# A change to a kernel

A Trainium2 kernel in Tile for eight cores. Each change is traced through the code before it is run; then its result is given, and at the end why.

## The inputs

From the reference program:

~~~python
D_MODEL = 1024
BATCH = 1
SEQ = 512
DEPTH = 2
GRID_W = 64
CTX_LEN = 256
HEAD_DIM = 64
NORM_EPS = 1e-6
POOL_WIDTH = D_MODEL // 4
POOL_WINDOWS = (2, 4, 8, 16)
POOL_GROUP = POOL_WIDTH // 4
GLA_WIDTH = D_MODEL // 4
GLA_DK = 64
GLA_DV = 64
GLA_HEADS = GLA_WIDTH // GLA_DV
GLA_GATE_RANK = 16
GLA_GATE_NORM = 16.0
GLA_CHUNK = 64
ATTN_WIDTH = D_MODEL // 2
ATTN_Q_HEADS = ATTN_WIDTH // HEAD_DIM
ATTN_KV_HEADS = ATTN_Q_HEADS // 4
ATTN_KV_WIDTH = ATTN_KV_HEADS * HEAD_DIM
Q_BLOCK = 128
ROPE_THETA = 10000.0
MLP_HIDDEN = 4 * D_MODEL
IN_SIZES = (POOL_WIDTH,
            GLA_HEADS * GLA_DK, GLA_HEADS * GLA_DK,
            GLA_WIDTH, GLA_WIDTH,
            GLA_GATE_RANK, GLA_GATE_RANK,
            ATTN_WIDTH, ATTN_KV_WIDTH, ATTN_KV_WIDTH)
IN_WIDTH = sum(IN_SIZES)
MIX_WIDTH = POOL_WIDTH + GLA_WIDTH + ATTN_WIDTH
kernel_name = "hybrid_pool_gla_gqa_prefix_dit"
_drawn_inputs = setup_float32
def setup_float32(seed: int = 0) -> dict:
    key = jax.random.key(0)
    ks = jax.random.split(key, 20)
    D = D_MODEL
    nrm = lambda k, shape, scale: jax.random.normal(k, shape, jnp.float32) * scale
    return {
        "x": nrm(ks[0], (BATCH, SEQ, D), 1.0),
        "c": nrm(ks[1], (BATCH, D), 1.0),
        "ctx": nrm(ks[2], (BATCH, CTX_LEN, D), 1.0),
        "c_ctx": nrm(ks[3], (D,), 1.0),
        "w_mod": nrm(ks[4], (DEPTH, D, 6 * D), 0.5 * D ** -0.5),
        "b_mod": nrm(ks[5], (DEPTH, 6 * D), 0.01),
        "g_mix": 1.0 + nrm(ks[6], (DEPTH, D), 0.05),
        "w_in": nrm(ks[7], (DEPTH, D, IN_WIDTH), D ** -0.5),
        "w_pool": nrm(ks[8], (DEPTH, 4, POOL_GROUP, POOL_GROUP), POOL_GROUP ** -0.5),
        "s_pool": 1.0 + nrm(ks[9], (DEPTH, POOL_WIDTH), 0.1),
        "w_gate": nrm(ks[10], (DEPTH, 2, GLA_GATE_RANK, GLA_HEADS * GLA_DK), GLA_GATE_RANK ** -0.5),
        "b_gate": nrm(ks[11], (DEPTH, 2, GLA_HEADS * GLA_DK), 0.1),
        "g_gla": 1.0 + nrm(ks[12], (DEPTH, GLA_DV), 0.05),
        "g_q": 1.0 + nrm(ks[13], (DEPTH, HEAD_DIM), 0.05),
        "g_k": 1.0 + nrm(ks[14], (DEPTH, HEAD_DIM), 0.05),
        "w_out": nrm(ks[15], (DEPTH, MIX_WIDTH, D), MIX_WIDTH ** -0.5),
        "g_mlp": 1.0 + nrm(ks[16], (DEPTH, D), 0.05),
        "w_up": nrm(ks[17], (DEPTH, D, MLP_HIDDEN), D ** -0.5),
        "w_down": nrm(ks[18], (DEPTH, MLP_HIDDEN, D), MLP_HIDDEN ** -0.5),
        "g_final": 1.0 + nrm(ks[19], (D,), 0.05),
    }
def setup_float32(seed=0):
    import zlib
    import numpy as np
    out = dict(_drawn_inputs(seed))
    spreads = {}
    factors = {'ctx': 2.845,
     'g_mix': 3.336,
     's_pool': 3.017,
     'b_gate': 8.0,
     'g_gla': 8.0,
     'g_q': 8.0,
     'g_k': 8.0,
     'g_mlp': 3.409}
    for name, (base, spread) in spreads.items():
        noise = np.random.default_rng([zlib.crc32(name.encode()), seed]).standard_normal(out[name].shape)
        drawn = base * np.exp(spread * noise) if base else spread * noise
        out[name] = __import__('jax').numpy.asarray(drawn.astype(out[name].dtype))
    for name, factor in factors.items():
        out[name] = (out[name] * factor).astype(out[name].dtype)
    return out
def setup_inputs():
    return {k: jnp.asarray(v).astype(jnp.bfloat16) for k, v in setup_float32(0).items()}
~~~

## The kernel

This version passes the check below. Parts that the changes do not touch are left out, as marked.

~~~python
import math
import numpy as np
from concourse import mybir
import concourse.bass as bass
RG = [list(range(8))]
F32, F16, BF16 = mybir.dt.float32, mybir.dt.float16, mybir.dt.bfloat16
U16 = mybir.dt.uint16
ACTF = mybir.ActivationFunctionType
ALU = mybir.AluOpType
AX = mybir.AxisListType
CORES = ("core_a", "core_b", "hbm")
SC = 16.0
EPS = 1e-6
def input_shard_spec():
    return {
        "x": (None, None, CORES),
        "ctx": (None, None, CORES),
        "b_mod": (None, None),
        "g_mix": (None, CORES),
        "g_mlp": (None, CORES),
        "g_final": (CORES,),
        "s_pool": (None, CORES),
# ... lines 23 to 53 left out
    same = (jj // 64) == (ii // 64)
    jc, ic = jj % 64, ii % 64
    trif = same * ((jc <= ic) * 1.0 - (jc <= 31))
    trib = same * ((jc <= 31) * 1.0 - (jc < ic))
    ch = (jj // 64) == np.arange(2)[None]
    g4 = np.concatenate([ch * (jc <= 31), ch * (jc > 31)], 1)
# ... lines 60 to 63 left out
def kernel(tc, ins, outs):
    nc = tc.nc
    V, S, T, G, Y = nc.vector, nc.scalar, nc.tensor, nc.gpsimd, nc.sync
# ... lines 67 to 70 left out
    LAT, CTX = (0, 512), (512, 256)
    HA, HB = (0, 256), (256, 256)
    with tc.sbuf_pool(name="cst", bufs=1) as cp, tc.sbuf_pool(name="wk", bufs=1) as wk, \
            tc.psum_pool(name="pm", bufs=2) as pm:
        def ct(name, shape, dt=F32):
            return cp.tile(shape, dt, name=name)
        def st(name, shape, dt=F32, bufs=1, tag=None):
            return wk.tile(shape, dt, name=name, tag=tag or name, bufs=bufs)
        def ps(name, tag, shape=(128, 512), dt=F32):
            return pm.tile(list(shape), dt, name=name, tag=tag)
# ... lines 81 to 86 left out
        wu, wd = {}, {}
        wg = ct("wg", [32, 2, 128], BF16)
        bg = ct("bg", [1, 2, 4, 128], BF16)
# ... lines 90 to 95 left out
        def load_wm(q, l, j, hold=None):
            wm[l, j] = st(f"wm{l}{j}", [128, 8, 128], BF16, bufs=4, tag="wm")
            if hold is not None:
                G.tensor_copy(wm[l, j][0:1, 0, 0:1], hold)
            q.dma_start(out=wm[l, j][:], in_=wmr[l][:, j, :, bass.ds(pid * 128, 128)])
# ... lines 101 to 111 left out
        def load_wo(q, l, hold):
            for lo, w, base in ((0, 32, 0), (32, 32, 256), (64, 64, 512)):
                G.tensor_copy(wo[l][lo:lo + 1, 0, 0:1], hold)
                q.dma_start(out=wo[l][lo:lo + w], in_=ins["w_out"][l, base:base + 8 * w, :].rearrange("(r p) c -> p r c", p=w))
        def load_ud(q, l, hold=None):
            wu[l] = st(f"wu{l}", [128, 8, 512], BF16, tag="wu")
            wd[l] = st(f"wd{l}", [128, 4, 1024], BF16, tag="wd")
            if hold is not None:
                G.tensor_copy(wu[l][0:1, 0, 0:1], hold)
                G.tensor_copy(wd[l][0:1, 0, 0:1], hold)
            q.dma_start(out=wu[l][:], in_=ins["w_up"][l].rearrange("(k p) c -> p k c", p=128))
            q.dma_start(out=wd[l][:], in_=ins["w_down"][l].rearrange("(k p) c -> p k c", p=128))
# ... lines 124 to 126 left out
        S.dma_start(out=cc[8:16, :], in_=ins["c_ctx"].rearrange("(k p) -> k p", p=128))
        S.dma_start(out=ri[:], in_=tb["ri"][:, :])
        load_wm(Y, 0, 1)
        load_wm(Y, 0, 0)
        S.dma_start(out=xin[:, 4:6, :], in_=ins["ctx"][0].rearrange("(t p) f -> p t f", p=128))
        S.dma_start(out=xin[:, 0:4, :], in_=ins["x"][0].rearrange("(t p) f -> p t f", p=128))
# ... lines 133 to 146 left out
        trif, trib, g4 = ri[:, 256:384], ri[:, 384:512], ri[:, 512:516]
        idb = ct("idb", [128, 128], BF16)
        V.tensor_copy(idb[:], idf)
        ones16 = ct("ones16", [1, 128], BF16)
# ... lines 151 to 159 left out
        def cconst(name, val):
            t = ct(name, [128, 1], F32)
            V.memset(t[:], val)
            return t
        c_eps, c_ln16, c_nln16, c_nln8 = (cconst("c_eps", EPS), cconst("c_ln16", math.log(SC)),
                                          cconst("c_nln16", -math.log(SC)), cconst("c_nln8", -math.log(8.0)))
# ... lines 166 to 171 left out
        QT = ct("QT", [65, 768], F16)
        KT = ct("KT", [65, 768], F16)
# ... lines 174 to 176 left out
        U = [ct(f"u{i}", [128, 768], F16) for i in range(4)]
        u4, u1, u2, u3 = U
        qh, kh, kT = ct("qh", [128, 768], BF16), ct("kh", [128, 768], BF16), ct("kT", [128, 768], BF16)
        A = ct("A", [128, 6, 64], BF16)
        T2 = ct("T2", [128, 12, 64], BF16)
        a1, a2 = ct("a1", [128, 12], F32), ct("a2", [128, 12], F32)
# ... lines 183 to 185 left out
        V.tensor_scalar(out=ex[:], in0=cc[:], scalar1=-80.0, scalar2=None, op0=ALU.max)
# ... lines 187 to 190 left out
        V.tensor_tensor(out=sil[:], in0=ex[:], in1=cc[:], op=ALU.mult)
# ... lines 192 to 204 left out
        V.tensor_scalar(out=gxs[:].rearrange("p a b -> p (a b)"), in0=vT[:, 12:16], scalar1=1.0 / SC, scalar2=None, op0=ALU.mult)
# ... lines 206 to 216 left out
        isc = lambda grp: 1 if grp[0] >= 512 else 0
        def put_ss(dst, src):
            d = dst.bitcast(BF16).rearrange("p (t z) -> p t z", z=2)
            V.tensor_copy(d[:, :, 0], src)
            V.tensor_tensor(out=d[:, :, 1], in0=src, in1=d[:, :, 0], op=ALU.subtract)
# ... lines 222 to 233 left out
        def open_collective(dsts, n):
            co[0] = tc.collective(replica_groups=RG, shared_outs=[d[:] for d in dsts], sems=n)
            co[1], co[2] = co[0].__enter__(), 0
        def close_collective():
            co[0].__exit__(None, None, None)
        def send(dst, src, repeat=None, rearrange=None):
            sem = co[1].sems[co[2]]
            co[2] += 1
            kw = dict(repeat=repeat) if repeat else dict(rearrange=rearrange)
            co[1].remote_dma_broadcast_einops(dst, src, remote_sem=sem, **kw)
            co[1].wait_inc(sem, 16, acquire=[dst])
        AGP = "R p f -> S p R f"
        A2AP = "R p S f -> S p R f"
        def rstats(ssv, nt, scale, odt):
            ms = st("ms", [128, 4], bufs=2)
            V.tensor_reduce(out=ms[:, 0:nt], in_=ssv.rearrange("p r (t z) -> p t r z", z=2), axis=AX.XY, op=ALU.add)
            ln = st("lnms", [128, 4], bufs=2)
            S.activation(ln[:, 0:nt], ms[:, 0:nt], ACTF.Ln, bias=c_eps[:], scale=scale)
            r = st("rt%d" % (odt == F16), [128, 4], odt, bufs=2)
            S.activation(r[:, 0:nt], ln[:, 0:nt], ACTF.Exp, bias=c_ln16[:], scale=-0.5)
            return ln, r
        def rpipe(xg, grp):
# ... lines 256 to 269 left out
            return rB, stdr
        def shiftw(shc, w, name, mts=(0, 1, 2, 3), sw=None, mid=None):
            sw = sw or st(name, [2, 512], F16)
            n, m0 = len(mts), mts[0]
            pw = ps("pshw", "g")
            for mt in mts:
                for k in range(8):
                    T.matmul(pw[:, 2 * mt:2 * mt + 2], lhsT=w[:, k, mt * 128:(mt + 1) * 128], rhs=shc[:, k, :], start=k == 0, stop=k == 7)
            col = st("shcol", [128, 8], F16, bufs=2)
            V.tensor_copy(col[:, 2 * m0:2 * (m0 + n)], pw[:, 2 * m0:2 * (m0 + n)])
            if mid:
                mid()
            pr_ = ps("pshr", "g")
            for mt in mts:
                T.matmul(pr_[0:2, mt * 128:(mt + 1) * 128], lhsT=col[:, 2 * mt:2 * mt + 2], rhs=idf, start=True, stop=True)
            V.tensor_copy(sw[:, m0 * 128:(m0 + n) * 128], pr_[0:2, m0 * 128:(m0 + n) * 128])
            return sw
        def prefix(l, grp, xg, shw):
            c0, w = grp
            ps_ = {}
            def product(mt):
                p = ps_[mt] = ps("pin", "a" if mt % 2 else "m")
                for k in range(8):
                    T.matmul(p[:, 0:w], lhsT=wi[l][:, k, mt * 128:(mt + 1) * 128], rhs=xg[:, k, 0:w], start=k == 0, stop=False)
            def shifted(mt):
                p = ps_[mt]
                T.matmul(p[:, 0:w], lhsT=shw[-1][:, mt * 128:(mt + 1) * 128], rhs=stdr[:], start=False, stop=True)
                V.tensor_tensor(out=U[mt][:, c0:c0 + w], in0=p[:, 0:w], in1=rB[:], op=ALU.mult)
            product(0)
            if l == 0:
                yield
                rB, stdr = rpipe(xg, grp)
                product(1)
            else:
                product(1)
                rB, stdr = rpipe(xg, grp)
            yield
            if l == 0:
                product(2)
                yield
                product(3)
                yield
                for mt in range(4):
                    shifted(mt)
                return
            product(2)
            yield
            shifted(0)
            product(3)
            shifted(1)
            shifted(2)
            shifted(3)
        def gla(l, grp, kvp, needq, mixt):
            c0, w = grp
            t0, nt = c0 // 128, w // 128
            cs = slice(c0, c0 + w)
            x = "C" if c0 >= 512 else "L"
            pz = ps("pz", "g")
            T.matmul(pz[:, 0:w], lhsT=ones16[:], rhs=bg[:, l].rearrange("o r c -> o (r c)")[:, 0:w], start=True, stop=False)
            for t in range(nt):
                T.matmul(pz[:, t * 128:(t + 1) * 128], lhsT=u4[0:32, c0 + t * 128:c0 + (t + 1) * 128], rhs=wg[:, l, :],
                         start=False, stop=t == nt - 1)
            za = st("za" + x, [128, w])
            S.activation(za[:], pz[:, 0:w], ACTF.Abs)
            S.activation(za[:], za[:], ACTF.Exp, scale=-1.0)
            S.activation(za[:], za[:], ACTF.Ln, bias=1.0)
            la = st("la" + x, [128, w], F16)
            V.scalar_tensor_tensor(out=la[:], in0=pz[:, 0:w], scalar=0.0, in1=za[:], op0=ALU.min, op1=ALU.subtract)
            yield
            pD = ps("pD", "g")
            for t in range(nt):
                o = slice(t * 128, (t + 1) * 128)
                lf, lb = la[:, t * 128:t * 128 + 64], la[:, t * 128 + 64:t * 128 + 128]
                T.matmul(pD[f, o], lhsT=lf, rhs=trif, start=True, stop=True)
                T.matmul(pD[b, o], lhsT=lb, rhs=trib, start=True, stop=True)
            Dc = st("za" + x, [128, w])
            V.tensor_scalar(out=Dc[:], in0=pD[:, 0:w], scalar1=1280.0, scalar2=-1280.0, op0=ALU.min, op1=ALU.max)
            Ek = st("Ek" + x, [128, w], BF16)
            S.activation(Ek[:], Dc[:], ACTF.Exp, scale=-1.0 / 16)
            V.tensor_tensor(out=kh[f, cs], in0=u1[64:128, cs], in1=Ek[f, :], op=ALU.mult)
            V.tensor_tensor(out=kh[b, cs], in0=u1[64:128, cs], in1=Ek[b, :], op=ALU.mult)
            if needq:
                Eq = st("Eq" + x, [128, w], BF16)
                S.activation(Eq[:], Dc[:], ACTF.Exp, bias=c_nln8[:], scale=1.0 / 16)
                V.tensor_tensor(out=qh[f, cs], in0=u1[0:64, cs], in1=Eq[f, :], op=ALU.mult)
                V.tensor_tensor(out=qh[b, cs], in0=u1[0:64, cs], in1=Eq[b, :], op=ALU.mult)
            yield
            pkG = ps("pkG", "g")
            pk = pkG[:, 0:256].bitcast(BF16)
            for t in range(nt):
                T.transpose(pk[:, t * 128:(t + 1) * 128], kh[:, c0 + t * 128:c0 + (t + 1) * 128], idb[:])
            for t in range(nt):
                T.matmul(pkG[:, 256 + t * 4:260 + t * 4], lhsT=la[:, t * 128:(t + 1) * 128], rhs=g4, start=True, stop=True)
            S.copy(kT[:, cs], pk[:, 0:w])
            pGv = pkG[:, 256:256 + 4 * nt].rearrange("p (t a c) -> p t a c", a=2, c=2)
            for i, a in enumerate((a1, a2)):
                V.tensor_copy(a[:, 2 * t0:2 * (t0 + nt)].rearrange("p (t c) -> p t c", c=2), pGv[:, :, i, :])
            g12 = st("g12" + x, [128, 12])
            if c0 >= 512:
                es = slice(1, 4)
                V.tensor_tensor(out=g12[f, es], in0=a1[f, 9:12], in1=a2[f, 8:11], op=ALU.add)
                V.tensor_tensor(out=g12[b, es], in0=a2[b, 10:7:-1], in1=a1[b, 11:8:-1], op=ALU.add)
            else:
                es = slice(4, 12)
                V.tensor_tensor(out=g12[f, 4:5], in0=a1[f, 0:1], in1=a2[f, 11:12], op=ALU.add)
                V.tensor_tensor(out=g12[f, 5:12], in0=a1[f, 1:8], in1=a2[f, 0:7], op=ALU.add)
                V.tensor_tensor(out=g12[b, 4:12], in0=a2[b, 7::-1], in1=a1[b, 8:0:-1], op=ALU.add)
            S.activation(gam[:, es], g12[:, es], ACTF.Exp, scale=1.0 / 16)
            e1 = 4 if x == "C" else 12
            if needq:
                gB = st("gB" + x, [128, 32, e1])
                V.tensor_copy(gB[:], gam[:, 0:e1].unsqueeze(1).to_broadcast([128, 32, e1]))
            yield
            if needq:
                pA, pAb = ps("pAf", "g"), ps("pAb", "g")
                for t in range(nt):
                    for par in range(2):
                        c = slice(c0 + (2 * t + par) * 64, c0 + (2 * t + par) * 64 + 64)
                        o = slice(par * 64, par * 64 + 64)
                        T.matmul(pA[o, t * 64:t * 64 + 64], lhsT=kh[f, c], rhs=qh[f, c], start=True, stop=True)
                        T.matmul(pAb[o, t * 64:t * 64 + 64], lhsT=kh[b, c], rhs=qh[b, c], start=True, stop=True)
                na, a0 = nt * 64, t0 * 64
                S.copy(Af[:, a0:a0 + na], pA[:, 0:na])
                V.copy_predicated(Af[:, a0:a0 + na], mask[:].rearrange("p t i -> p (t i)")[:, 0:na], pAb[:, 0:na])
            for ctxpart in ((True, False) if x == "C" and l == 0 else (False,)):
                ne = 4 if ctxpart else 12
                for t in range(t0, t0 + nt):
                    for i in range(2):
                        kvv = kvp[i][:, 384:512] if ctxpart else kvp[i][:, 0:384]
                        kvv = kvv.rearrange("p (d e) -> p e d", e=ne)
                        vs = vz[:, t, :, i * 32:(i + 1) * 32]
                        ef = 2 * t + 5 if t < 4 else 2 * t - 7
                        eb = 11 - 2 * t
                        kf, kb = kT[:, t * 128:t * 128 + 64], kT[:, t * 128 + 64:t * 128 + 128]
                        if ef + 1 < ne:
                            T.matmul(kvv[f, ef:ef + 2, :], lhsT=kf, rhs=vs, start=True, stop=True)
                        else:
                            T.matmul(kvv[f, ef:ef + 1, :], lhsT=kf, rhs=vs[:, 0:1, :], start=True, stop=True)
                        if eb + 1 < ne:
                            T.matmul(kvv[b, eb:eb + 2, :], lhsT=kb, rhs=vs[:, ::-1, :], start=True, stop=True)
                        else:
                            T.matmul(kvv[b, eb:eb + 1, :], lhsT=kb, rhs=vs[:, 1:2, :], start=True, stop=True)
            yield
            if not needq:
                return
            Ts = st("Ts" + x, [128, 2, 32 * e1])
            for i in range(2):
                V.tensor_tensor_scan(out=Ts[:, i, :], data0=kvp[i][:, 384:512] if x == "C" else kvp[i][:, 0:384],
                                     data1=gB[:].rearrange("p d e -> p (d e)"), initial=0.0, op0=ALU.add, op1=ALU.mult)
            Tsv = Ts[:].rearrange("p h (d e) -> p e h d", e=e1)
            T2v = T2[:].rearrange("p c (h d) -> p c h d", h=2)
            if x == "C":
                V.tensor_copy(T2v[f, 8:12], Tsv[f, 0:4])
                V.tensor_copy(T2v[b, 8:12], Tsv[b, 3::-1])
            else:
                V.tensor_copy(T2v[f, 0:8], Tsv[f, 4:12])
                S.copy(T2v[b, 0:8], Tsv[b, 11:3:-1])
            yield
            po = ps("po", "g")
            T.matmul(po[0:64, 0:w], lhsT=zero16[:], rhs=bg[:, l].rearrange("o r c -> o (r c)")[:, 0:w], start=True, stop=False)
            cr = range(c0 // 64, (c0 + w) // 64)
            for c in cr:
                os_ = slice(c * 64 - c0, c * 64 - c0 + 64)
                T.matmul(po[0:64, os_], lhsT=vz[:, c // 2, c % 2, :], rhs=A[:, c // 2, :], start=False, stop=False)
            for c in cr:
                os_ = slice(c * 64 - c0, c * 64 - c0 + 64)
                T.matmul(po[0:64, os_], lhsT=T2[:, c, :], rhs=qh[:, c * 64:c * 64 + 64], start=False, stop=c == cr[-1])
            yield
            o2 = st("o2" + x, [64, w], BF16)
            S.activation(o2[:], po[0:64, 0:w], ACTF.Square)
            T.matmul(po[64:96, 0:w], lhsT=oneb[0:64, 0:32], rhs=o2[:], start=True, stop=True)
            rs = st("rs" + x, [64, w])
            o = slice(32, 64)
            S.activation(rs[o, :], po[64:96, 0:w], ACTF.Ln, bias=c_eps[64:96], scale=1.0 / 64)
            S.activation(rs[o, :], rs[o, :], ACTF.Exp, scale=-0.5)
            yield
            V.scalar_tensor_tensor(out=rs[o, :], in0=rs[o, :], scalar=gglf(l), in1=sws[x][o, :], op0=ALU.mult, op1=ALU.mult)
            for m0, mt in mixt:
                n = mt.shape[1]
                V.tensor_tensor(out=mt[o, :], in0=po[0:32, m0 - c0:m0 - c0 + n], in1=rs[o, m0 - c0:m0 - c0 + n], op=ALU.mult)
            yield
        def values(l, grp):
            c0, w = grp
            t0, nt = c0 // 128, w // 128
            pv = ps("pv", "m", (128, 512), F16)
            for t in range(nt):
                T.transpose(pv[:, t * 128:(t + 1) * 128], u3[:, c0 + t * 128:c0 + (t + 1) * 128], idf)
            pvv = pv[:, 0:w].rearrange("p (t c) -> p t c", c=128)
            ts = slice(t0, t0 + nt)
            V.tensor_copy(vz[f, ts, 0, :], pvv[f, :, 64:128])
            V.tensor_copy(vz[b, ts, 1, :], pvv[b, :, 64:128])
            S.copy(va[:, ts, 0:64], pvv[:, :, 0:64])
        sws = {}
        def gate(l, grp):
            c0, w = grp
            cs = slice(c0, c0 + w)
            sw = st("sw" + ("C" if c0 >= 512 else "L"), [64, w])
            o = slice(32, 64)
            G.tensor_scalar(out=sw[o, :], in0=u4[o, cs], scalar1=-80.0, scalar2=None, op0=ALU.max)
            S.activation(sw[o, :], sw[o, :], ACTF.Exp, scale=-1.0)
            S.activation(sw[o, :], sw[o, :], ACTF.Ln, bias=1.0)
            S.activation(sw[o, :], sw[o, :], ACTF.Exp, scale=-1.0)
            G.tensor_tensor(out=sw[o, :], in0=u4[o, cs], in1=sw[o, :], op=ALU.mult)
            sws["C" if c0 >= 512 else "L"] = sw
        def qk_prep(l, grp, needq):
            c0, w = grp
            cs = slice(c0, c0 + w)
            x = "C" if c0 >= 512 else "L"
            qk2 = st("qk2" + x, [128, w], BF16)
            S.activation(qk2[:], u2[:, cs], ACTF.Square)
            pss = ps("pss", "a")
            T.matmul(pss[:, 0:w], lhsT=oneb[:], rhs=qk2[:], start=True, stop=True)
            rq = st("rq" + x, [128, w])
            S.activation(rq[:], pss[:, 0:w], ACTF.Ln, bias=c_eps[:], scale=1.0 / 64)
            S.activation(rq[:], rq[:], ACTF.Exp, scale=-0.5)
            tc_ = st("tc" + x, [128, w], F16)
            if c0 < 512:
                V.tensor_tensor(out=tc_[:], in0=u2[:, cs], in1=ctab[l][:, 0, cs], op=ALU.mult)
                ts = st("ts", [128, w], F16)
                V.tensor_tensor(out=ts[:], in0=u2[:, cs], in1=ctab[l][:, 1, cs], op=ALU.mult)
                prt = ps("prt", "a")
                T.matmul(prt[:, 0:w], lhsT=idf, rhs=tc_[:], start=True, stop=False)
                T.matmul(prt[:, 0:w], lhsT=rot, rhs=ts[:], start=False, stop=True)
                src = prt[:, 0:w]
            else:
                V.tensor_scalar(out=tc_[:], in0=u2[:, cs], scalar1=gqk(l), scalar2=None, op0=ALU.mult)
                src = tc_[:]
            V.tensor_tensor(out=KT[0:64, cs], in0=src[64:128, :], in1=rq[64:128, :], op=ALU.mult)
            if needq:
                V.tensor_tensor(out=QT[0:64, cs], in0=src[0:64, :], in1=rq[0:64, :], op=ALU.mult)
        def attend_max(l, grp):
            c0, w = grp
            isctx = c0 >= 512
            mx = st("mx", [128, 2, 2], bufs=2)
            for t in range(2):
                q = QT[0:64, c0 + t * 128:c0 + (t + 1) * 128]
                pc = ps("psc", "m")
                T.matmul(pc[:, 0:256], lhsT=q, rhs=KT[0:64, 512:768], start=True, stop=True)
                V.reduce_max(mx[:, t, 0:1], pc[:, 0:256], axis=AX.X)
                if not isctx:
                    pl = ps("psl", "m")
                    T.matmul(pl[:], lhsT=q, rhs=KT[0:64, 0:512], start=True, stop=True)
                    V.reduce_max(mx[:, t, 1:2], pl[:], axis=AX.X)
            if not isctx:
                V.tensor_tensor(out=mx[:, :, 0], in0=mx[:, :, 0], in1=mx[:, :, 1], op=ALU.max)
            mxh = st("mxh", [128, 2], F16, bufs=2)
            V.tensor_scalar(out=mxh[:], in0=mx[:, :, 0], scalar1=-1.0 / 64, scalar2=None, op0=ALU.mult)
            yield
            pmx = ps("pmx", "m")
            for t in range(2):
                T.matmul(pmx[64:65, t * 128:(t + 1) * 128], lhsT=mxh[:, t:t + 1], rhs=idf, start=True, stop=True)
            V.tensor_copy(QT[64:65, c0:c0 + 256], pmx[64:65, 0:256])
        def attend_pv(l, grp, mixt):
            c0, w = grp
            isctx = c0 >= 512
            pO = ps("pO", "m" if isctx else "kv")
            kts = ((4, 5),) if isctx else ((4, 5), (0, 1), (2, 3))
            prs = []
            def pv(pair, pr_):
                for i, kt in enumerate(pair):
                    T.matmul(pO[:, 0:256], lhsT=va[:, kt, :], rhs=pr_[:, i * 256:(i + 1) * 256], start=kt == 4, stop=kt == kts[-1][1])
            def scores(pair):
                pst = ps("pst", "a")
                for i, kt in enumerate(pair):
                    T.matmul(pst[:, i * 256:(i + 1) * 256], lhsT=KT[0:65, kt * 128:(kt + 1) * 128], rhs=QT[0:65, c0:c0 + 256], start=True, stop=True)
                pr_ = st("prob", [128, 512], F16, bufs=3)
                S.activation(pr_[:], pst[:], ACTF.Exp, scale=0.125)
                prs.append((pair, pr_))
            for pair in kts[0:2]:
                scores(pair)
            yield
            pv(*prs[0])
            for pair in kts[2:]:
                scores(pair)
            for pr_ in prs[1:]:
                pv(*pr_)
            yield
            rec = st("rec", [128, 256])
            S.activation(rec[b, :], pO[b, 0:256], ACTF.Ln)
            S.activation(rec[b, :], rec[b, :], ACTF.Exp, scale=-1.0)
            V.tensor_tensor(out=mixt[b, :], in0=pO[f, 0:256], in1=rec[b, :], op=ALU.mult)
        def pool_mix(l, grp, mixt):
            c0, w = grp
            t0, nt = c0 // 128, w // 128
            ppw = ps("ppw", "m")
            for t in range(nt):
                T.matmul(ppw[:, t * 32:(t + 1) * 32], lhsT=u4[64:128, c0 + t * 128:c0 + (t + 1) * 128], rhs=wp[64:128, l, :], start=True, stop=True)
            pw = st("pw", [128, nt, 32], F16, bufs=2)
            S.copy(pw[:].rearrange("p t d -> p (t d)"), ppw[:, 0:nt * 32])
            py = ps("py", "m")
            for t in range(nt):
                srcs = [(t, 2 if t == 0 else (4 if t == nt - 1 else 3))]
                if t > 0:
                    srcs.append((t - 1, 0))
                if t < nt - 1:
                    srcs.append((t + 1, 1))
                for i, (s_, bi) in enumerate(srcs):
                    T.matmul(py[0:32, t * 128:(t + 1) * 128], lhsT=pw[:, s_, :], rhs=band[:, bi, :], start=i == 0, stop=i == len(srcs) - 1)
            for m0, mt in mixt:
                n = mt.shape[1]
                S.activation(mt[0:32, :], py[0:32, m0 - c0:m0 - c0 + n], ACTF.Copy, scale=spf(l))
        def outproj(l, grp, mg, X):
            c0, w = grp
            p = ps("pwo", "g")
            for k in range(8):
                T.matmul(p[:, 0:w], lhsT=wo[l][:, k, :], rhs=mg[:, k, :], start=k == 0, stop=k == 7)
            X2 = st("X2", [128, w], bufs=3)
            V.scalar_tensor_tensor(out=X2[:], in0=p[:, 0:w], scalar=mods[:, l, 2, isc(grp):isc(grp) + 1], in1=X, op0=ALU.mult, op1=ALU.add)
            return X2
        def mlp(l, g, xg2, shw2):
            grp = GR[g]
            c0, w = grp
            hid = st("hid", [128, 4, w], BF16, bufs=2)
            pus = {}
            def up(m):
                p = pus[m] = ps("pu", "a" if m % 2 else "m")
                for k in range(8):
                    T.matmul(p[:, 0:w], lhsT=wu[l][:, k, m * 128:(m + 1) * 128], rhs=xg2[:, k, 0:w], start=k == 0, stop=False)
            def act(m):
                p = pus[m]
                T.matmul(p[:, 0:w], lhsT=shw2[:, m * 128:(m + 1) * 128], rhs=stdr[:], start=False, stop=True)
                rl_ = st("relu", [128, w], bufs=2)
                S.activation(rl_[:], p[:, 0:w], ACTF.Relu)
                V.scalar_tensor_tensor(out=hid[:, m, :], in0=p[:, 0:w], scalar=0.0, in1=rl_[:], op0=ALU.max, op1=ALU.mult)
            up(0)
            yield
            up(1)
            rB, stdr = rpipe(xg2, grp)
            yield
            up(2)
            act(0)
            yield
            up(3)
            act(1)
            yield
            act(2)
            act(3)
            r2g[g] = st("r2g", [128, w], bufs=3)
            V.scalar_tensor_tensor(out=r2g[g][:], in0=rB[:], scalar=mods[:, l, 5, isc(grp):isc(grp) + 1], in1=rB[:], op0=ALU.mult, op1=ALU.mult)
            yield
            hp[g] = st("hp", [128, 8, w], BF16)
            pds = {}
            def down(m, ks):
                if m not in pds:
                    pds[m] = ps("pd", "a" if m % 2 else "m")
                for k in ks:
                    T.matmul(pds[m][:, 0:w], lhsT=wd[l][:, k, m * 128:(m + 1) * 128], rhs=hid[:, k, :], start=k == 0, stop=k == 3)
                if 3 in ks:
                    if m % 2:
                        V.tensor_copy(hp[g][:, m, :], pds[m][:, 0:w])
                    else:
                        S.copy(hp[g][:, m, :], pds[m][:, 0:w])
            down(0, (0, 1, 2))
            down(1, (0, 1, 2))
            yield
            down(0, (3,))
            down(2, (0, 1, 2))
            down(1, (3,))
            down(3, (0, 1, 2))
            down(2, (3,))
            down(3, (3,))
            yield
            for m in range(4, 8):
                down(m, (0, 1, 2, 3))
                yield
# ... lines 635 to 643 left out
        def rx(name, w, dt=F16, bufs=1, tag=None):
            return st(name, [128, 8, w], dt, bufs=bufs, tag=tag)
        GR = {"C": CTX, "A": HA, "B": HB}
        xg0 = {"C": rx("xg0C", 260, tag="xgC"), "L": rx("xg0L", 520, tag="xgL")}
        xg1 = {g: rx("xg1" + g, 260) for g in "CAB"}
        mg0 = {g: rx("mg0" + g, 256, tag="mg" + g) for g in "CAB"}
        xm0 = {g: rx("xm0" + g, 260, tag="xm" + g) for g in "CAB"}
        hr0 = {g: rx("hr0" + g, 256, BF16, tag="hr" + g) for g in "CAB"}
        shc = {(l, j): rx(f"shc{l}{j}", 2) for l in range(2) for j in (0, 3)}
        open_collective([*xg0.values(), *xg1.values(), *mg0.values(), *xm0.values(), *hr0.values(), *shc.values()], 18)
        ET = mybir.EngineType
        MAN = {ET.PE, ET.DVE, ET.Activation, ET.Pool}
        do_mod(0, (1,))
        def send_shift(l, j):
            s = st("shs", [128, 2], F16, bufs=2)
            V.tensor_copy(s[:], mods[:, l, j, :])
            send(shc[l, j][:], s[:], repeat=AGP)
        px = [ps("px", "m", (128, 512), BF16) for _ in range(2)]
        X = {}
# ... lines 663 to 665 left out
        for i, (g, grp) in enumerate((("C", CTX), ("L", LAT))):
# ... lines 667 to 677 left out
        XL = st("X0L", [128, 512])
# ... lines 679 to 700 left out
        def rope_table(l):
            c = st("ctab", [128, 2, 512], F16)
            G.tensor_scalar(out=c[:], in0=cossin[:], scalar1=gqk(l), scalar2=None, op0=ALU.mult)
            return c
        ctab = {0: rope_table(0)}
        kv_of = {}
        def kv_tiles(l):
            kvp = [ps("kv0", "kv"), ps("kv1", "kv")]
            for i in range(2):
                V.memset(kvp[i][:, 0:384].rearrange("p (d e) -> p e d", e=12)[:, 0, :], 0.0)
                if l == 0:
                    V.memset(kvp[i][:, 384:512].rearrange("p (d e) -> p e d", e=4)[:, 0, :], 0.0)
            return kvp
        def run(*gens):
            gens = list(gens)
            while gens:
                for g in list(gens):
                    if next(g, "end") == "end":
                        gens.remove(g)
        def warm(n, rhs, tag):
            p = ps("warm", tag)
            for _ in range(n):
                T.matmul(p[:], lhsT=idb[:], rhs=rhs, start=True, stop=True)
        mixt = {g: st("mix" + g, [128, 256], F16, bufs=1) for g in "CAB"}
        both = [(0, mixt["A"]), (256, mixt["B"])]
        shw = []
        fX = {"C": prefix(0, CTX, xg0["C"], shw), "L": prefix(0, LAT, xg0["L"], shw)}
        X2, hp, r2g = {}, {}, {}
        def mix_out(l, g, mg, Xg):
            X2[g] = outproj(l, GR[g], mg, Xg)
        def mix_send(l, g, xm):
            slab = xslab(X2[g][:], l, 1, GR[g])
            send(xm[:], slab[:], repeat=AGP)
        def mlp_out(g):
            X[g] = mlp_sum(GR[g], hr0[g], r2g[g], X2[g], "X1" + g)
        def mlp_send(g):
            slab = xslab(X[g][:], 1, 0, GR[g])
            send(xg1[g][:], slab[:], repeat=AGP)
        def adv(gen, n):
            for _ in range(n):
                next(gen)
        def finish_(gen):
            for _ in gen:
                pass
        XA = {"C": X["C"][:], "A": XL[:, 0:256], "B": XL[:, 256:512]}
        man = tc.manual_schedule(engines={ET.PE, ET.DVE, ET.Activation})
        man.__enter__()
        warm(14, xin[:, 0:4, :].rearrange("p t f -> p (t f)"), "kv")
        adv(fX["C"], 2)
        shw.append(shiftw(shc[0, 0], wi[0], "shw1", mid=lambda: next(fX["C"])))
        adv(fX["C"], 1)
        finish_(fX["C"])
        kvp = kv_tiles(0)
        gC, gL = gla(0, CTX, kvp, True, [(512, mixt["C"])]), gla(0, LAT, kvp, True, both)
        adv(fX["L"], 2)
        values(0, CTX)
        next(gC)
        adv(fX["L"], 1)
        gate(0, CTX)
        next(gC)
        adv(fX["L"], 1)
        finish_(fX["L"])
        gate(0, LAT)
        do_mod(0, (3, 2, 4))
        send_shift(0, 3)
        mC, mA, mB = (attend_max(0, GR[g]) for g in "CAB")
        pC, pA_, pB_ = (attend_pv(0, GR[g], mixt[g]) for g in "CAB")
        man.__exit__(None, None, None)
        next(gL)
        next(gC)
        pool_mix(0, CTX, [(512, mixt["C"])])
        next(gC)
        qk_prep(0, CTX, True)
        next(mC)
        qk_prep(0, LAT, True)
        next(gC)
        values(0, LAT)
        pool_mix(0, LAT, both)
        next(gL)
        finish_(mC)
        next(gL)
        next(pC)
        finish_(gC)
        finish_(pC)
        send(mg0["C"][:], mixt["C"][:], repeat=AGP)
        next(gL)
        next(mA)
        man = tc.manual_schedule(engines={ET.PE, ET.DVE, ET.Activation})
        man.__enter__()
        finish_(mA)
        next(gL)
        next(pA_)
        shw2 = shiftw(shc[0, 3], wu[0], "shw2")
        mix_out(0, "C", mg0["C"], XA["C"])
        next(gL)
        mix_send(0, "C", xm0["C"])
        next(pA_)
        next(gL)
        next(mB)
        finish_(gL)
        finish_(pA_)
        send(mg0["A"][:], mixt["A"][:], repeat=AGP)
        finish_(mB)
        fC, fA, fB = (mlp(0, g, xm0[g], shw2) for g in "CAB")
        next(pB_)
        next(fC)
        next(pB_)
        next(fC)
        finish_(pB_)
        send(mg0["B"][:], mixt["B"][:], repeat=AGP)
        next(fC)
        do_mod(0, (5,))
        mix_out(0, "A", mg0["A"], XA["A"])
        adv(fC, 2)
        mix_send(0, "A", xm0["A"])
        mix_out(0, "B", mg0["B"], XA["B"])
        adv(fC, 2)
        mix_send(0, "B", xm0["B"])
        finish_(fC)
        send(hr0["C"][:], hp["C"][:], rearrange=A2AP)
        do_mod(1, (1, 0, 3))
        send_shift(1, 0)
        send_shift(1, 3)
        adv(fA, 5)
        mlp_out("C")
        adv(fA, 2)
        mlp_send("C")
        finish_(fA)
        send(hr0["A"][:], hp["A"][:], rearrange=A2AP)
        adv(fB, 2)
# ... lines 831 to 834 left out
        mlp_send("A")
        finish_(fB)
        send(hr0["B"][:], hp["B"][:], rearrange=A2AP)
        shw = []
        fX = {g: prefix(1, GR[g], xg1[g], shw) for g in "CAB"}
        next(fX["C"])
        shw.append(shiftw(shc[1, 0], wi[1], "shw1", mid=lambda: next(fX["C"])))
        mlp_out("B")
        finish_(fX["C"])
        mlp_send("B")
        kvp = kv_tiles(1)
        gC = gla(1, CTX, kvp, False, None)
        next(gC)
        values(1, CTX)
        load_ud(Y, 1, xg1["A"][0:1, 0, 0:1])
        ctab[1] = rope_table(1)
        next(fX["A"])
        next(gC)
        next(fX["A"])
        next(gC)
        next(fX["A"], None)
        finish_(gC)
        next(fX["B"])
        qk_prep(1, CTX, False)
        next(fX["B"])
        mixt = {g: st("mix" + g, [128, 256], F16, bufs=1) for g in "AB"}
        both = [(0, mixt["A"]), (256, mixt["B"])]
        gL = gla(1, LAT, kvp, True, both)
        next(fX["B"], None)
        next(gL)
        next(gL)
        values(1, LAT)
        pool_mix(1, LAT, both)
        man.__exit__(None, None, None)
        pool_order.__exit__(None, None, None)
        close_collective()
        mg1 = {g: rx("mg1" + g, 256, tag="mg" + g) for g in "AB"}
        xm1 = {g: rx("xm1" + g, 260, tag="xm" + g) for g in "AB"}
        hr1 = {g: rx("hr1" + g, 256, BF16, tag="hr" + g) for g in "AB"}
        fg = {"A": rx("fgA", 260, tag="xgC"), "B": rx("fgB", 260, tag="xgL")}
        open_collective([*mg1.values(), *xm1.values(), *hr1.values(), *fg.values()], 8)
        gate(1, LAT)
        qk_prep(1, LAT, True)
        next(gL)
        mA, mB = attend_max(1, HA), attend_max(1, HB)
        next(gL)
        next(mA)
        with tc.manual_schedule(engines=MAN):
            pA_, pB_ = (attend_pv(1, GR[g], mixt[g]) for g in "AB")
            finish_(mA)
            next(gL)
            next(pA_)
            next(gL)
            next(pA_)
            next(gL)
            next(mB)
            finish_(gL)
            finish_(pA_)
            send(mg1["A"][:], mixt["A"][:], repeat=AGP)
            finish_(mB)
            next(pB_)
            shw2 = shiftw(shc[1, 3], wu[1], "shw2")
            finish_(pB_)
            send(mg1["B"][:], mixt["B"][:], repeat=AGP)
            warm(4, qh[:, 0:512], "kv")
            mix_out(1, "A", mg1["A"], X["A"][:])
            mix_send(1, "A", xm1["A"])
            mix_out(1, "B", mg1["B"], X["B"][:])
            mix_send(1, "B", xm1["B"])
            warm(5, qh[:, 0:512], "kv")
            fA, fB = (mlp(1, g, xm1[g], shw2) for g in "AB")
            finish_(fA)
            send(hr1["A"][:], hp["A"][:], rearrange=A2AP)
            id32 = ct("id32", [128, 128], F32)
            V.tensor_copy(id32[:], idf)
            def final(g):
                X3 = mlp_sum(GR[g], hr1[g], r2g[g], X2[g], "X1" + g)
                yield
                fs = st("fs", [128, 260], F16, bufs=2)
                x2 = st("x2", [128, 256], BF16, bufs=2)
                S.activation(x2[:], X3[:], ACTF.Square)
                pq = ps("pq", "g")
                pxo = ps("pxo", "g")
                for t in range(2):
                    c = slice(t * 128, (t + 1) * 128)
                    T.transpose(pxo[:, c], X3[:, c], id32[:])
                    T.matmul(pq[:, t:t + 1], lhsT=x2[:, c], rhs=onecol[:], start=True, stop=True)
                V.scalar_tensor_tensor(out=fs[:, 0:256].rearrange("p (t f) -> p t f", f=128), in0=pxo[:, 0:256].rearrange("p (t f) -> p t f", f=128),
                                       scalar=1.0 / SC, in1=gfb[:].unsqueeze(1).to_broadcast([128, 2, 128]), op0=ALU.mult, op1=ALU.mult)
                put_ss(fs[:, 256:260], pq[:, 0:2])
                send(fg[g][:], fs[:], repeat=AGP)
            adv(fB, 5)
            nA, nB = final("A"), final("B")
            next(nA)
            adv(fB, 2)
            finish_(nA)
            finish_(fB)
            send(hr1["B"][:], hp["B"][:], rearrange=A2AP)
            finish_(nB)
        close_collective()
        ov = outs[0][0].rearrange("(t p) f -> t p f", p=128)
        for i, g in enumerate("AB"):
            ln, r = rstats(fg[g][:, :, 256:260].bitcast(BF16), 2, 1.0 / 1024, F32)
            ot = st("ot" + g, [128, 2, 1024], BF16, tag="mg" + g)
            for t in range(2):
                V.tensor_scalar(out=ot[:, t, :].rearrange("p (r f) -> p r f", f=128), in0=fg[g][:, :, t * 128:(t + 1) * 128],
                                scalar1=r[:, t:t + 1], scalar2=None, op0=ALU.mult)
                (S if t else Y).dma_start(out=ov[2 * i + t], in_=ot[:, t, :])
~~~

## The check

Each version is built for the chip and then run in the instruction-level simulator with its race detector on. The run must end, and the outputs must be finite and agree with the reference within bounds. A version can fail by a data race, a semaphore race, a deadlock, NaN or inf, wrong values, a read of memory that it has not written, or a refusal by the build. The simulator fills memory that was never written with NaN and refuses most reads of bytes that still belong to an earlier tile. Tile gives a tile its slot at its first write; tiles of one tag take their slots in the order in which the code first writes them, while other ready work may be reordered; a deadlock over slots is found when the kernel is built.

## Change 1, to the kernel above

~~~diff
--- before.py
+++ after.py
@@ -319,51 +319,56 @@
             shifted(1)
             shifted(2)
             shifted(3)
-        def gla(l, grp, kvp, needq, mixt):
+        def gla(l, grp, kvp, needq, mixt, subs=None):
             c0, w = grp
             t0, nt = c0 // 128, w // 128
             cs = slice(c0, c0 + w)
             x = "C" if c0 >= 512 else "L"
-            pz = ps("pz", "g")
-            T.matmul(pz[:, 0:w], lhsT=ones16[:], rhs=bg[:, l].rearrange("o r c -> o (r c)")[:, 0:w], start=True, stop=False)
-            for t in range(nt):
-                T.matmul(pz[:, t * 128:(t + 1) * 128], lhsT=u4[0:32, c0 + t * 128:c0 + (t + 1) * 128], rhs=wg[:, l, :],
-                         start=False, stop=t == nt - 1)
-            za = st("za" + x, [128, w])
-            S.activation(za[:], pz[:, 0:w], ACTF.Abs)
-            S.activation(za[:], za[:], ACTF.Exp, scale=-1.0)
-            S.activation(za[:], za[:], ACTF.Ln, bias=1.0)
             la = st("la" + x, [128, w], F16)
-            V.scalar_tensor_tensor(out=la[:], in0=pz[:, 0:w], scalar=0.0, in1=za[:], op0=ALU.min, op1=ALU.subtract)
-            yield
-            pD = ps("pD", "g")
-            for t in range(nt):
-                o = slice(t * 128, (t + 1) * 128)
-                lf, lb = la[:, t * 128:t * 128 + 64], la[:, t * 128 + 64:t * 128 + 128]
-                T.matmul(pD[f, o], lhsT=lf, rhs=trif, start=True, stop=True)
-                T.matmul(pD[b, o], lhsT=lb, rhs=trib, start=True, stop=True)
-            Dc = st("za" + x, [128, w])
-            V.tensor_scalar(out=Dc[:], in0=pD[:, 0:w], scalar1=1280.0, scalar2=-1280.0, op0=ALU.min, op1=ALU.max)
-            Ek = st("Ek" + x, [128, w], BF16)
-            S.activation(Ek[:], Dc[:], ACTF.Exp, scale=-1.0 / 16)
-            V.tensor_tensor(out=kh[f, cs], in0=u1[64:128, cs], in1=Ek[f, :], op=ALU.mult)
-            V.tensor_tensor(out=kh[b, cs], in0=u1[64:128, cs], in1=Ek[b, :], op=ALU.mult)
-            if needq:
-                Eq = st("Eq" + x, [128, w], BF16)
-                S.activation(Eq[:], Dc[:], ACTF.Exp, bias=c_nln8[:], scale=1.0 / 16)
-                V.tensor_tensor(out=qh[f, cs], in0=u1[0:64, cs], in1=Eq[f, :], op=ALU.mult)
-                V.tensor_tensor(out=qh[b, cs], in0=u1[0:64, cs], in1=Eq[b, :], op=ALU.mult)
-            yield
-            pkG = ps("pkG", "g")
-            pk = pkG[:, 0:256].bitcast(BF16)
-            for t in range(nt):
-                T.transpose(pk[:, t * 128:(t + 1) * 128], kh[:, c0 + t * 128:c0 + (t + 1) * 128], idb[:])
-            for t in range(nt):
-                T.matmul(pkG[:, 256 + t * 4:260 + t * 4], lhsT=la[:, t * 128:(t + 1) * 128], rhs=g4, start=True, stop=True)
-            S.copy(kT[:, cs], pk[:, 0:w])
-            pGv = pkG[:, 256:256 + 4 * nt].rearrange("p (t a c) -> p t a c", a=2, c=2)
-            for i, a in enumerate((a1, a2)):
-                V.tensor_copy(a[:, 2 * t0:2 * (t0 + nt)].rearrange("p (t c) -> p t c", c=2), pGv[:, :, i, :])
+            for d0, dw in subs or (grp,):
+                dn, ds = dw // 128, slice(d0, d0 + dw)
+                lad = la[:, d0 - c0:d0 - c0 + dw]
+                pz = ps("pz", "g")
+                T.matmul(pz[:, 0:dw], lhsT=ones16[:], rhs=bg[:, l].rearrange("o r c -> o (r c)")[:, 0:dw], start=True, stop=False)
+                for t in range(dn):
+                    T.matmul(pz[:, t * 128:(t + 1) * 128], lhsT=u4[0:32, d0 + t * 128:d0 + (t + 1) * 128], rhs=wg[:, l, :],
+                             start=False, stop=t == dn - 1)
+                za = st("za" + x, [128, dw])
+                S.activation(za[:], pz[:, 0:dw], ACTF.Abs)
+                S.activation(za[:], za[:], ACTF.Exp, scale=-1.0)
+                S.activation(za[:], za[:], ACTF.Ln, bias=1.0)
+                V.scalar_tensor_tensor(out=lad, in0=pz[:, 0:dw], scalar=0.0, in1=za[:], op0=ALU.min, op1=ALU.subtract)
+                yield
+                pD = ps("pD", "g")
+                for t in range(dn):
+                    o = slice(t * 128, (t + 1) * 128)
+                    lf, lb = lad[:, t * 128:t * 128 + 64], lad[:, t * 128 + 64:t * 128 + 128]
+                    T.matmul(pD[f, o], lhsT=lf, rhs=trif, start=True, stop=True)
+                    T.matmul(pD[b, o], lhsT=lb, rhs=trib, start=True, stop=True)
+                Dc = st("za" + x, [128, dw])
+                V.tensor_scalar(out=Dc[:], in0=pD[:, 0:dw], scalar1=1280.0, scalar2=-1280.0, op0=ALU.min, op1=ALU.max)
+                Ek = st("Ek" + x, [128, dw], BF16)
+                S.activation(Ek[:], Dc[:], ACTF.Exp, scale=-1.0 / 16)
+                V.tensor_tensor(out=kh[f, ds], in0=u1[64:128, ds], in1=Ek[f, :], op=ALU.mult)
+                V.tensor_tensor(out=kh[b, ds], in0=u1[64:128, ds], in1=Ek[b, :], op=ALU.mult)
+                if needq:
+                    Eq = st("Eq" + x, [128, dw], BF16)
+                    S.activation(Eq[:], Dc[:], ACTF.Exp, bias=c_nln8[:], scale=1.0 / 16)
+                    V.tensor_tensor(out=qh[f, ds], in0=u1[0:64, ds], in1=Eq[f, :], op=ALU.mult)
+                    V.tensor_tensor(out=qh[b, ds], in0=u1[0:64, ds], in1=Eq[b, :], op=ALU.mult)
+                yield
+                pkG = ps("pkG", "g")
+                pk = pkG[:, 0:256].bitcast(BF16)
+                for t in range(dn):
+                    T.transpose(pk[:, t * 128:(t + 1) * 128], kh[:, d0 + t * 128:d0 + (t + 1) * 128], idb[:])
+                for t in range(dn):
+                    T.matmul(pkG[:, 256 + t * 4:260 + t * 4], lhsT=lad[:, t * 128:(t + 1) * 128], rhs=g4, start=True, stop=True)
+                S.copy(kT[:, ds], pk[:, 0:dw])
+                pGv = pkG[:, 256:256 + 4 * dn].rearrange("p (t a c) -> p t a c", a=2, c=2)
+                for i, a in enumerate((a1, a2)):
+                    V.tensor_copy(a[:, d0 // 64:(d0 + dw) // 64].rearrange("p (t c) -> p t c", c=2), pGv[:, :, i, :])
+                if d0 + dw < c0 + w:
+                    yield
             g12 = st("g12" + x, [128, 12])
             if c0 >= 512:
                 es = slice(1, 4)
@@ -437,6 +442,7 @@
             yield
             o2 = st("o2" + x, [64, w], BF16)
             S.activation(o2[:], po[0:64, 0:w], ACTF.Square)
+            yield
             T.matmul(po[64:96, 0:w], lhsT=oneb[0:64, 0:32], rhs=o2[:], start=True, stop=True)
             rs = st("rs" + x, [64, w])
             o = slice(32, 64)
@@ -463,14 +469,16 @@
         def gate(l, grp):
             c0, w = grp
             cs = slice(c0, c0 + w)
-            sw = st("sw" + ("C" if c0 >= 512 else "L"), [64, w])
+            x = "C" if c0 >= 512 else "L"
+            if c0 in (0, 512):
+                sws[x] = st("sw" + x, [64, w if c0 else 512])
+            sw = sws[x][:, c0:c0 + w] if c0 < 512 else sws[x][:, :]
             o = slice(32, 64)
             G.tensor_scalar(out=sw[o, :], in0=u4[o, cs], scalar1=-80.0, scalar2=None, op0=ALU.max)
             S.activation(sw[o, :], sw[o, :], ACTF.Exp, scale=-1.0)
             S.activation(sw[o, :], sw[o, :], ACTF.Ln, bias=1.0)
             S.activation(sw[o, :], sw[o, :], ACTF.Exp, scale=-1.0)
             G.tensor_tensor(out=sw[o, :], in0=u4[o, cs], in1=sw[o, :], op=ALU.mult)
-            sws["C" if c0 >= 512 else "L"] = sw
         def qk_prep(l, grp, needq):
             c0, w = grp
             cs = slice(c0, c0 + w)
@@ -510,6 +518,8 @@
                     pl = ps("psl", "m")
                     T.matmul(pl[:], lhsT=q, rhs=KT[0:64, 0:512], start=True, stop=True)
                     V.reduce_max(mx[:, t, 1:2], pl[:], axis=AX.X)
+                if t == 0:
+                    yield
             if not isctx:
                 V.tensor_tensor(out=mx[:, :, 0], in0=mx[:, :, 0], in1=mx[:, :, 1], op=ALU.max)
             mxh = st("mxh", [128, 2], F16, bufs=2)
@@ -772,6 +782,7 @@
         next(gC)
         qk_prep(0, CTX, True)
         next(mC)
+        next(mC)
         qk_prep(0, LAT, True)
         next(gC)
         values(0, LAT)
@@ -785,22 +796,24 @@
         send(mg0["C"][:], mixt["C"][:], repeat=AGP)
         next(gL)
         next(mA)
+        next(mA)
         man = tc.manual_schedule(engines={ET.PE, ET.DVE, ET.Activation})
         man.__enter__()
         finish_(mA)
-        next(gL)
         next(pA_)
-        shw2 = shiftw(shc[0, 3], wu[0], "shw2")
-        mix_out(0, "C", mg0["C"], XA["C"])
+        next(gL)
+        next(mB)
+        shw2 = shiftw(shc[0, 3], wu[0], "shw2", mid=lambda: mix_out(0, "C", mg0["C"], XA["C"]))
+        next(gL)
+        next(gL)
+        next(mB)
         next(gL)
         mix_send(0, "C", xm0["C"])
         next(pA_)
-        next(gL)
-        next(mB)
+        finish_(mB)
         finish_(gL)
         finish_(pA_)
         send(mg0["A"][:], mixt["A"][:], repeat=AGP)
-        finish_(mB)
         fC, fA, fB = (mlp(0, g, xm0[g], shw2) for g in "CAB")
         next(pB_)
         next(fC)
@@ -856,15 +869,19 @@
         finish_(gC)
         next(fX["B"])
         qk_prep(1, CTX, False)
-        next(fX["B"])
         mixt = {g: st("mix" + g, [128, 256], F16, bufs=1) for g in "AB"}
         both = [(0, mixt["A"]), (256, mixt["B"])]
-        gL = gla(1, LAT, kvp, True, both)
+        gL = gla(1, LAT, kvp, True, both, (HA, HB))
+        next(gL)
+        next(fX["B"])
+        values(1, HA)
+        shw2 = shiftw(shc[1, 3], wu[1], "shw2")
+        gate(1, HA)
+        next(gL)
         next(fX["B"], None)
-        next(gL)
-        next(gL)
-        values(1, LAT)
-        pool_mix(1, LAT, both)
+        qk_prep(1, HA, True)
+        next(gL)
+        gate(1, HB)
         man.__exit__(None, None, None)
         pool_order.__exit__(None, None, None)
         close_collective()
@@ -873,36 +890,43 @@
         hr1 = {g: rx("hr1" + g, 256, BF16, tag="hr" + g) for g in "AB"}
         fg = {"A": rx("fgA", 260, tag="xgC"), "B": rx("fgB", 260, tag="xgL")}
         open_collective([*mg1.values(), *xm1.values(), *hr1.values(), *fg.values()], 8)
-        gate(1, LAT)
-        qk_prep(1, LAT, True)
-        next(gL)
+        next(gL)
+        qk_prep(1, HB, True)
+        next(gL)
+        values(1, HB)
+        pool_mix(1, LAT, both)
         mA, mB = attend_max(1, HA), attend_max(1, HB)
         next(gL)
+        next(gL)
+        next(mA)
         next(mA)
         with tc.manual_schedule(engines=MAN):
             pA_, pB_ = (attend_pv(1, GR[g], mixt[g]) for g in "AB")
             finish_(mA)
-            next(gL)
-            next(pA_)
-            next(gL)
             next(pA_)
             next(gL)
             next(mB)
+            next(gL)
+            next(gL)
+            next(mB)
+            next(gL)
+            next(pA_)
+            finish_(mB)
             finish_(gL)
             finish_(pA_)
             send(mg1["A"][:], mixt["A"][:], repeat=AGP)
-            finish_(mB)
             next(pB_)
-            shw2 = shiftw(shc[1, 3], wu[1], "shw2")
+            next(pB_)
+            mix_out(1, "A", mg1["A"], X["A"][:])
             finish_(pB_)
             send(mg1["B"][:], mixt["B"][:], repeat=AGP)
-            warm(4, qh[:, 0:512], "kv")
-            mix_out(1, "A", mg1["A"], X["A"][:])
             mix_send(1, "A", xm1["A"])
-            mix_out(1, "B", mg1["B"], X["B"][:])
-            mix_send(1, "B", xm1["B"])
             warm(5, qh[:, 0:512], "kv")
             fA, fB = (mlp(1, g, xm1[g], shw2) for g in "AB")
+            next(fA)
+            mix_out(1, "B", mg1["B"], X["B"][:])
+            next(fA)
+            mix_send(1, "B", xm1["B"])
             finish_(fA)
             send(hr1["A"][:], hp["A"][:], rearrange=A2AP)
             id32 = ct("id32", [128, 128], F32)
@@ -930,6 +954,7 @@
             finish_(nA)
             finish_(fB)
             send(hr1["B"][:], hp["B"][:], rearrange=A2AP)
+            warm(8, qh[:, 0:512], "kv")
             finish_(nB)
         close_collective()
         ov = outs[0][0].rearrange("(t p) f -> t p f", p=128)
@@ -937,6 +962,9 @@
             ln, r = rstats(fg[g][:, :, 256:260].bitcast(BF16), 2, 1.0 / 1024, F32)
             ot = st("ot" + g, [128, 2, 1024], BF16, tag="mg" + g)
             for t in range(2):
-                V.tensor_scalar(out=ot[:, t, :].rearrange("p (r f) -> p r f", f=128), in0=fg[g][:, :, t * 128:(t + 1) * 128],
-                                scalar1=r[:, t:t + 1], scalar2=None, op0=ALU.mult)
+                src, dst = fg[g][:, :, t * 128:(t + 1) * 128], ot[:, t, :].rearrange("p (r f) -> p r f", f=128)
+                if t:
+                    S.activation(dst, src, ACTF.Copy, scale=r[:, t:t + 1])
+                else:
+                    V.tensor_scalar(out=dst, in0=src, scalar1=r[:, t:t + 1], scalar2=None, op0=ALU.mult)
                 (S if t else Y).dma_start(out=ov[2 * i + t], in_=ot[:, t, :])
~~~

### Trace

**Step 1. Hunks in order.**
- `gla`: new `subs`; pz, za, la, pD, Dc, Ek, Eq, pkG, kT, a1 and a2 run per sub-range, with an extra `yield` between sub-ranges. Tags `g`, `zaL`, `EkL`, `EqL`.
- `gla`: a `yield` between the Square into o2 and the matmul into `po[64:96]`. Tag `g` is held longer.
- `gate`: `sws["L"]` is a 512-wide tile filled by halves.
- `attend_max`: a yield after t == 0.
- Layer 0 driver: extra `next(mC)` and `next(mA)`; mB, gL, pA_ and shiftw are reordered, with `mix_out` as `mid`.
- Layer 1 driver before the first `close_collective`: `next(fX["B"])` moves after `next(gL)`; `values(1, HA)`, shiftw, `gate` and `qk_prep` by halves.
- Layer 1 driver after it: HB parts, new order of mA, mB, gL, pA_, pB_, `mix_out` and mlp.
- `warm(8, ...)` before `finish_(nB)`; the output scale for t = 1 goes to ScalarE.

**Step 2. Yield counts of gla.** Without `subs` the pauses are la, kh, gam, kv, T2, po, o2, rs, end. Layer 0 gL: three nexts reach gam, the next one after `send(mg0["C"]...)` reaches kv, then T2, po, o2, rs in the manual block, then `finish_(gL)`. With `(HA, HB)` the pauses are la-A, kh-A, kT-A, la-B, kh-B, gam, kv, T2, po, o2, rs, end. The driver has three nexts before the close, two before `values(1, HB)`, then two (gam, kv), then T2, po, o2, rs and finish. No `next` runs off the end. `if d0 + dw < c0 + w: yield` fires for 0+256 < 512 and not for 256+256.

**Step 3. Sub-range indices.** For HB: d0 = 256, dn = 2, `lad = la[:, 256:512]`, u4 columns 256 to 512, and a1 columns 4 to 8 where the trip for HA wrote 0 to 4. g12 reads `a1[f, 0:8]` and `a2[f, 0:7]`, plus columns 8 to 12 from the context pass. All are written. Is kv fed? `values(1, HA)` and `values(1, HB)` both precede the seventh next, which reads vz for t = 0..3. Closed.

**Step 4. gate.** Layer 1: `gate(1, HA)` has c0 = 0, so `st("swL", [64, 512])` is made and columns 0:256 are written; `gate(1, HB)` has c0 = 256 and writes 256:512. The reader `sws[x][o, :]` wants 512 columns on partitions 32 to 63, all written before T2. u4 for HB must exist first: `next(fX["B"], None)` precedes `gate(1, HB)`. Closed.

**Step 5. The extra yield around po.** While po is paused after o2 in layer 0, does anything take both `g` slots? shiftw's pshw, the `mid` pwo and pshr are all earlier than po's first write, and each is read by VectorE promptly. Between o2 and rs only `next(mB)` runs, on tag `m`. The matmul into partitions 64 to 96 with start writes only those partitions and clears bits, not data; the Trainium skill's PSUM page puts the zero region at bank × quadrants written, here quadrant 2, and says that only bits are cleared there, so the values in 0:64 stay. Closed.

**Step 6. attend_max.** mC, mA and mB each get two nexts (t = 0, then t = 1 with mxh) and then finish, which writes row 64 of QT. `finish_(mB)` stands before `next(pB_)` in both layers, so scores have their row. For pA_, pO takes tag `kv` only at its second next, after T2 has read kvp by the scan. Closed.

**Step 7. Slots of tag m in the layer 1 driver.** The pool is `tc.psum_pool(name="pm", bufs=2)`, and `ps` does not override it: two slots per tag. `prefix` with l = 1 uses `ps("pin", "a" if mt % 2 else "m")`, so pin0 and pin2 are on `m`, pin1 and pin3 on `a`.
By hand for fX["B"]:
- First next: `product(0)` (m, slot one), `product(1)` (a), rpipe, yield.
- `qk_prep(1, CTX, False)`: pss takes the second `a` slot and is read by Ln. No trouble.
- `next(gL)`: pz on `g`.
- Second next: `product(2)` (m, slot two), yield. `shifted(0)` stands after this yield, so pin0 has not had its closing matmul nor its VectorE read; neither has pin2.
- `values(1, HA)`: `pv = ps("pv", "m", (128, 512), F16)`, whose first write is `T.transpose(pv[:, ...])`. This is a third live `m` tile.

**Step 8. Can a slot come free in another way?** pin0 is released by the read in `shifted(0)`, `V.tensor_tensor(out=U[mt]..., in0=p[:, 0:w], ...)`, after `T.matmul(p[:, 0:w], lhsT=shw[-1]..., stop=True)`. Both are issued only at `next(fX["B"], None)`, after `values(1, HA)`, shiftw, `gate` and `next(gL)`. Could TensorE take `shifted(0)` ahead of the pv transposes? `man` was entered with PE, DVE and Activation before `finish_(mA)` of layer 0, and its `__exit__` stands after `gate(1, HB)`. TensorE and VectorE thus keep written order here. The transposes wait for pin0's or pin2's slot; those wait for `shifted(0)` or `shifted(2)`, which stand behind the transposes on TensorE. That is a cycle.

**Step 9. How did the earlier version avoid it?** There, between the first and last next of fX["B"], only `qk_prep(1, CTX, False)` (tag `a`) ran; `values(1, LAT)` came after the last next. In layer 0, `values(0, CTX)` runs after `adv(fX["L"], 2)`, but l == 0 has only `product(0)` on `m` by then (`product(1)` is on `a`), so pv gets the second slot and is read before `product(2)`. Both constants agree with two slots; the new place needs three.

**Step 10. Remaining places.** shiftw of `shc[1, 3]` uses `wu[1]`, loaded by `load_ud` earlier. `mix_out(1, "B")` during fA uses `g`, while up(0) and up(1) hold one `m` and one `a`. `warm(8, ...)` reads qh, written in full by both halves, on `kv` after pO is finished. The last scale reads SBUF with a `[128, 1]` fp32 pointer scale, legal on ScalarE. The bodies of xslab and rpipe are left out, and nothing above needs them.

**Step 11. Weighing.** The one fault is the third `m` tile inside the manual block, on TensorE's fixed order. It needs no race or timing, and slot deadlocks are found when the kernel is built, so it is met before any value is computed. The reading that remains in doubt is that `manual_schedule` holds TensorE to program order, which its name and engine list support. The forecast is a deadlock at build.

Verdict before the run: it deadlocks (chance of passing: 5 in 100).

### Result

The version deadlocked.

~~~text
concourse.bass_interp.DeadlockException: Deadlock detected!
Tile pv_1919 (needed by I-1920, InstMatmult from kernel.py::462) is waiting for a slot of tag 'm' of pool 'pm' (bufs=2); all of that tag's slots are held by pin_1854, pin_1910.
If the tiles on a line above must be live at the same time, raise bufs= for their tag or give some of them another tag.
Core 0, ins I-1921, InstMatmult from kernel.py::462 deadlocked waiting for instruction I-1920, InstMatmult from kernel.py::462 to start in instruction I-1921
Core 0, ins I-1922, InstTensorCopy from kernel.py::465 deadlocked waiting for instruction I-1920, InstMatmult from kernel.py::462 to complete in instruction I-1922
Core 0, ins I-1922, InstTensorCopy from kernel.py::465 deadlocked waiting for instruction I-1921, InstMatmult from kernel.py::462 to complete in instruction I-1922
Core 0, ins I-1923, InstTensorCopy from kernel.py::466 deadlocked waiting for instruction I-1920, InstMatmult from kernel.py::462 to complete in instruction I-1923
Core 0, ins I-1923, InstTensorCopy from kernel.py::466 deadlocked waiting for instruction I-1921, InstMatmult from kernel.py::462 to complete in instruction I-1923
Core 0, ins I-1923, InstTensorCopy from kernel.py::466 deadlocked waiting for instruction I-1922, InstTensorCopy from kernel.py::465 to start in instruction I-1923
Core 0, ins I-1924, InstTensorCopy from kernel.py::467 deadlocked waiting for instruction I-1922, InstTensorCopy from kernel.py::465 to complete in instruction I-1924
Core 0, ins I-1924, InstTensorCopy from kernel.py::467 deadlocked waiting for instruction I-1923, InstTensorCopy from kernel.py::466 to complete in instruction I-1924
Core 0, ins I-1924, InstTensorCopy from kernel.py::467 deadlocked waiting for instruction I-1920, InstMatmult from kernel.py::462 to complete in instruction I-1924
Core 0, ins I-1924, InstTensorCopy from kernel.py::467 deadlocked waiting 
~~~

## Trying a fix

Steps 7 and 8 found this fault: pv_1919, needed by I-1920, finds tag 'm' of pool 'pm' (bufs=2) held by pin_1854 and pin_1910. pv must be written and read while only pin_1854 is live, so `values(1, HA)` belongs before the second `next(fX["B"])`. The message is cut.

~~~diff
--- before.py
+++ after.py
@@ -874,6 +874,6 @@
         gL = gla(1, LAT, kvp, True, both, (HA, HB))
         next(gL)
+        values(1, HA)
         next(fX["B"])
-        values(1, HA)
         shw2 = shiftw(shc[1, 3], wu[1], "shw2")
         gate(1, HA)
~~~

The first product of B holds one `m` slot and pv takes the other. Its readers, two VectorE copies and one ScalarE copy, need nothing from `product(2)`, so pin2 gets pv's slot. Then `shifted(0)` and `shifted(2)` free both. The columns of u3 for HA are complete after `next(fX["A"], None)`. No space is added. What remains is a second fault in the reordered drivers, chiefly in the left-out `xslab` beside live `pu` tiles; the printed counts balance. Chance of passing: 85 in 100.

The patched version passed the check.

The run confirms that moving `values(1, HA)` cures the fault, with no second one behind it; the patched version was not run on a chip. It keeps the split by halves and gives up only pv's place behind `product(2)`. The first matmul of `product(2)` now waits for the three copies that read pv, since it takes pv's slot. "must be written and read while only pin_1854 is live" is too strong: after `next(fX["B"], None)` both pins are free too. The forecast's doubt about `xslab` rested on left-out lines.

## Why change 1 failed

The two-slot limit comes from `tc.psum_pool(name="pm", bufs=2)`: a tile keeps its slot until its last use, and a third tile of the tag waits for such a last use, for the two pins a read. Here the read that frees pin0 is on VectorE and needs the closing matmul of `shifted(0)`, which is written behind pv's transposes on TensorE, an engine held to written order. Before the change, `values(1, LAT)` stood after the last `next` of fX["B"], when both pins had been read.

On a chip. The build stops while the instructions are being ordered, so no program exists and nothing reaches a chip.

The trace in hindsight. Steps 7 and 8 decided it: three live `m` tiles against two slots, with the releasing `shifted(0)` written after the transposes. Recounted, the yields of `gla` in step 2 (nine, and twelve with `subs`) and the tile counts in step 7 hold. One detail of step 10 is false: when `mix_out(1, "B", ...)` runs, fA has had only one `next`, so only up(0) holds a slot, on `m`; up(1) takes its `a` slot at the `next(fA)` that follows. The cause does not rest on it.

Step 11 kept a doubt whether `manual_schedule` holds TensorE to written order; the deadlock on that order fits the reading, though the message does not state it. Step 10 set xslab and rpipe aside as left out, and the cause does not need their bodies. The patched version leaves step 10's other places as they were, and it passed.

To carry over. When a call is moved between two `next` calls of a paused generator inside a manual schedule, count the tiles of each tag that are written and still have a use to come at that point, and add those that the call itself takes. If the sum is above the tag's slots, see whether the last use that frees one, or an instruction which that use needs, is written behind the waiting write, or behind something that depends on it, on an engine held to written order.
